# A change to a kernel

A Trainium2 kernel in raw Bass. Each change is traced through the code before it is run; then its result is given, and at the end why.

## The inputs

From the reference program:

~~~python
D_MODEL = 1024
BATCH = 1
SEQ = 512
DEPTH = 2
N_MIXERS = 2
CONV_CHANNELS = D_MODEL
CONV_WIDTH = 31
HEAD_DIM = 64
HEADS_PER_GROUP = 4
DILATION_PAIRS = ((128, 1), (512, 4), (2048, 16))
N_GROUPS = len(DILATION_PAIRS)
N_HEADS = N_GROUPS * HEADS_PER_GROUP
D_ATTN = N_HEADS * HEAD_DIM
N_BUCKETS = 32
REL_MAX_DISTANCE = 2048
D_FF = -(-8 * D_MODEL // (3 * 256)) * 256
EPS = 1e-6
N_CONV_LAYERS = (DEPTH + 1) // 2
N_ATTN_LAYERS = DEPTH // 2
NEG_INF = -1e30
DEPTH_2 = 1
RET_HEADS = 8
DSA_HEADS = 8
RET_WIDTH = RET_HEADS * HEAD_DIM
DSA_WIDTH = DSA_HEADS * HEAD_DIM
MIX_WIDTH = RET_WIDTH + DSA_WIDTH
IDX_HEADS = 8
IDX_DIM = 64
TOPK_MAX = 256
RET_CHUNK = 128
Q_BLOCK = 128
D_FF_2 = 2816
CONV_WIDTH_2 = 3
ROPE_THETA = 10000.0
IN_SIZES = (RET_WIDTH, RET_WIDTH, RET_WIDTH, RET_WIDTH,
            DSA_WIDTH, HEAD_DIM, HEAD_DIM,
            IDX_HEADS * IDX_DIM, IDX_DIM, IDX_HEADS)
_drawn_inputs = setup_inputs
def setup_inputs(seed=0):
    out = dict(first_inputs(seed))
    for name, value in second_inputs(seed + 1).items():
        if name != "x":
            out[name + "_2"] = value
    return out
def setup_inputs(seed=0):
    import zlib
    import numpy as np
    out = dict(_drawn_inputs(seed))
    spreads = {}
    factors = {'conv_b_pw1': 2.685,
     'conv_ln_b': 3.103,
     'mix_norm_post_2': 3.507,
     'ffn_norm_pre_2': 3.483,
     'ffn_norm_post_2': 5.084,
     'conv_b_2': 7.058}
    for name, (base, spread) in spreads.items():
        noise = np.random.default_rng([zlib.crc32(name.encode()), seed]).standard_normal(out[name].shape)
        drawn = base * np.exp(spread * noise) if base else spread * noise
        out[name] = __import__('jax').numpy.asarray(drawn.astype(out[name].dtype))
    for name, factor in factors.items():
        out[name] = (out[name] * factor).astype(out[name].dtype)
    return out
~~~

## The kernel

This version passes the check below. Parts that the changes do not touch are left out, as marked.

~~~python
import concourse.bass as bass
from concourse import mybir
from concourse.alu_op_type import AluOpType as ALU
from contextlib import ExitStack
F32 = mybir.dt.float32
F32R = mybir.dt.float32r
ACT = mybir.ActivationFunctionType
AX = mybir.AxisListType
P = 128
SEQ = 512
D_MODEL = 1024
DT = D_MODEL // P
CONV_WIDTH = 31
FF_TILES = 22
FF_HALF = FF_TILES // 2
EPS = 1e-6
COLS = 256
UNIT_K = FF_HALF
FIRST_COLS = DT // 2 * COLS
# ... lines 20 to 25 left out
VECS = [("norm_mix0", 8), ("norm_mix1", 8), ("norm_ffn0", 8), ("norm_ffn1", 8), ("final", 8),
        ("b_pw1", 16), ("w_dw", CONV_WIDTH * 8), ("b_dw", 8), ("ln_g", 8), ("ln_b", 8), ("b_pw2", 8),
        ("mix_pre", 8), ("mix_post", 8), ("ffn_pre", 8), ("ffn_post", 8), ("conv3_w", 3 * 44), ("conv3_b", 44), ("masks", 8)]
MIX0, FFN0, MIX1, FFN1, FINAL, MIX_POST, FFN_PRE, FFN_POST = range(8)
# ... lines 30 to 41 stand in the diff
BUCKETS = 32
NEG = -1e30
# ... lines 44 to 66 stand in the diff
        if 2 * t < GROUP_HEADS:
            jobs.append((t, [(0, 0, 128, [0]), (1, 128, 256, [0, 1])]))
            jobs.append((t, [(2, 0, 256, [1, 2]), (3, 256, 256, [2, 3])]))
        else:
            jobs.append((t, [(b, 128 * b, 128, [b]) for b in range(4)]))
# ... lines 72 to 87 left out
INP_KINDS = ["kv", "iq", "iq", "aq", "aq", "rk", "rq", "rv", "rk", "rq", "rv", "rg", "rg"]
# ... lines 89 to 91 left out
SLOTS = 16
# ... lines 93 to 102 left out
SUM0_AT, SPREAD0_AT = SLOTS + 2, SLOTS + 6
class Layer:
    def __init__(self, name, n, kt, base):
        self.name, self.n, self.kt, self.base = name, n, kt, base
class At:
    def __init__(self, c, i=None):
        self.c, self.i = c, i
    def v(self, mult=1, add=0):
        if self.i is None:
            return mult * self.c + add
        return self.i * (2 * mult) + (mult * self.c + add)
    def plus(self, n):
        return At(self.c + n, self.i)
    def half(self, mult, add):
        if self.i is None:
            return mult * (self.c // 2) + add
        return self.i * mult + (mult * (self.c // 2) + add)
    @property
    def parity(self):
        return self.c % 2
# ... lines 123 to 134 left out
def build(nc, a, out):
    layers, base = {}, 0
# ... lines 137 to 141 left out
    kts = [l.kt for l in order for _ in range(l.n)]
# ... lines 143 to 147 left out
    with ctx:
        top = [(nc.sbuf_base + 31) // 32 * 32]
        def sb(name, shape, dt=F32, at=None):
            size = 4
            for s in shape[1:]:
                size *= s
            size = (size + 31) // 32 * 32
            if at is None:
                at = top[0]
                top[0] += size
            return nc.alloc_sbuf_tensor_at(name, shape, dt, offset=at)
        X = sb("X", [P, DT, SEQ])
        h_at = top[0]
        H_hi = sb("H_hi", [P, DT, SEQ], F32R)
        H_lo = sb("H_lo", [P, DT, SEQ], F32R)
        w_at = top[0]
        W_raw = [sb(f"W_raw{b}", [P, UNIT_K * COLS]) for b in range(2)]
# ... lines 165 to 170 left out
        R = sb("R", [P, SEQ])
        STD = sb("STD", [P, SEQ])
        ss_at = top[0]
        SSUM = sb("SSUM", [P, SEQ])
        SQ = sb("SQ", [P, 2, SEQ])
        T_g = sb("T_g", [P, SEQ])
        T_u = sb("T_u", [P, SEQ])
        T_act = sb("T_act", [P, SEQ])
        T_hid = sb("T_hid", [P, SEQ])
        FG = sb("FG", [P, DT])
        STD4 = sb("STD4", [P, 4])
        R4 = sb("R4", [P, 4])
        warm = sb("warm", [P, 2])
        arena = (top[0] + 127) // 256 * 256 + 128
        HID_hi = sb("HID_hi", [P, FF_HALF, SEQ], F32R, at=arena)
        HID_lo = sb("HID_lo", [P, FF_HALF, SEQ], F32R, at=arena + FF_HALF * SEQ * 4)
        PADDED = SEQ + CONV_WIDTH - 1 + 2
        U = sb("U", [P, DT, PADDED], at=arena)
        CV = sb("CV", [P, DT, SEQ], at=arena + 2 * FF_HALF * SEQ * 4)
# ... lines 190 to 211 left out
        AQ = sb("AQ", [P, 4, SEQ], at=arena)
        RQK = sb("RQK", [P, 8, SEQ], at=arena + 8192)
        RVT = sb("RVT", [P, 4, SEQ], at=arena + 24576)
        IQ = sb("IQ", [P, 4, SEQ], at=arena + 32768)
        OA = sb("OA", [P, 4, SEQ], at=arena + 32768)
        E2 = sb("E2", [P, 2, SEQ], at=arena + 40960)
        CS = sb("CS", [P, 2, SEQ], at=arena + 45056)
# ... lines 219 to 223 left out
        ISC = sb("ISC", [P, 3, SEQ], at=arena + 59392)
# ... lines 225 to 232 left out
        NEGMAX = sb("NEGMAX", [P, 2, 2], at=arena + 69824)
        DEN = sb("DEN", [P, 2, 2], at=arena + 69856)
        RDEN = sb("RDEN", [P, 2, 2], at=arena + 69888)
# ... lines 236 to 246 stand in the diff
        LN_SQ = [SQ[:, 0, :], SQ[:, 1, :], T_u[:], T_act[:]]
        FIRST_SQ = [SSUM[:], SQ[:, 0, :], SQ[:, 1, :], T_g[:], T_u[:], T_act[:], T_hid[:], R[:]]
        bias_scratch = nc.dram_tensor("bias_scratch", (P, 12, DIAG), F32, kind="Internal").ap()
        bias_rows = nc.dram_tensor("bias_rows", (12, DIAG), F32, kind="Internal").ap()
        PS = [ctx.enter_context(nc.psum_tensor(f"PS{i}", [P, SEQ], F32)) for i in range(8)]
        AUX = PS[4:8]
        def vec(name, j, n=1):
            o = vec_at[name]
            if isinstance(j, At):
                return vecs[:, bass.ds(j.v(1, o), 1)]
            return vecs[:, o + j:o + j + 1]
        ident, ones, swap, dup, dupswap, headsum = (cmat[:, i, :] for i in range(6))
# ... lines 259 to 265 left out
        def tokens(ap, blk):
            return ap[:, blk * P:(blk + 1) * P]
# ... lines 268 to 283 left out
        def sem(name):
            return ctx.enter_context(nc.semaphore(name))
        x_in = [sem(f"x_in{i}") for i in range(4)]
        vec_in = sem("vec_in")
# ... lines 288 to 290 left out
        raw_in = [sem(f"raw_in{b}") for b in range(2)]
        gain_in = sem("gain_in")
        first_in = sem("first_in")
        first_lo = sem("first_lo")
        w_hi = sem("w_hi")
# ... lines 296 to 301 stand in the diff
        sq_made = sem("sq_made")
        ss_made = sem("ss_made")
        stat_ready = sem("stat_ready")
        std_made = sem("std_made")
        r_made = sem("r_made")
        r_ps = sem("r_ps")
        r_copied = sem("r_copied")
        act_scaled = sem("act_scaled")
        pool_tap = sem("pool_tap")
# ... lines 311 to 313 left out
        gate_in = sem("gate_in")
        gate_act = sem("gate_act")
        hid_made = sem("hid_made")
# ... lines 317 to 323 stand in the diff
        ln_sum_ready = sem("ln_sum_ready")
        xc_made = sem("xc_made")
        xc_sq = sem("xc_sq")
# ... lines 327 to 426 left out
        conv_pe = sem("conv_pe")
        conv_pe_taken = sem("conv_pe_taken")
# ... lines 429 to 436 left out
        def _(sp):
# ... lines 438 to 452 left out
            def swap_halves(j):
                r = ROPE_UNITS.index(j)
                for i in range(2):
                    sp.wait_ge(raw_made, 2 * r + 3 + i)
                    if r:
                        sp.wait_ge(rope_made, 2 * r - 1 + i)
                    src = T4[2 * (j % 2) + i]
                    for q in range(4):
                        o = q + 1 - 2 * (q % 2)
                        sp.dma_start(TS[i][32 * q:32 * q + 32, :], src[32 * o:32 * o + 32, :]).then_inc(sw_in[i], 16)
            def decay(t):
                if t < 2:
                    sp.wait_ge(isc_made, 21)
# ... lines 466 to 477 stand in the diff
                if k == 0:
                    with sp.Fori(0, L.n // 2 - 1) as i:
                        load(L, a[L.name], At(2, i))
                        load(L, a[L.name], At(3, i))
                    continue
# ... lines 483 to 520 left out
        def _(pe):
            def after(made, base):
                return lambda k: (made, base + k + 1)
            def product(b, kt, half, k, x_hi, x_lo, bank=None, first=0, last=None):
                dst = PS[2 * b + half if bank is None else bank]
# ... lines 526 to 561 left out
            def token_sum(n):
                pe.wait_ge(std_made, n)
                for part in range(3):
                    if part == 0:
                        pe.wait_ge(ss_made, SS_BASE[n] + SS_ADDS[n])
                    else:
                        pe.wait_ge(sq_made, 8 * n + 6 + part)
                    src = (SSUM, SQ[:, 0, :], SQ[:, 1, :])[part]
                    for b in range(4):
# ... lines 571 to 580 stand in the diff
                    last = nc.tensor.matmul(tokens(bank, b), R4[:, b:b + 1].to_broadcast([P, P]), ident, start=True, stop=True)
                last.then_inc(made, 1)
            def linear(name, x_hi=H_hi, x_lo=H_lo, ready=None, norm=None, beside_last=None):
# ... lines 584 to 600 left out
            def conv_tap(n):
                m, t = PE_TAPS[n]
                p = [x for x, _ in PE_TILES].index(m)
                c, x = n // CHUNK, n % CHUNK
                if n == 0:
# ... lines 606 to 622 stand in the diff
                if k == DT // 2:
                    pe.wait_ge(w_lo, 1)
                pe.wait_ge(h_lo_made, k + 1)
                for half in range(2):
                    last = product(0, L.kt, half, k, H_hi, H_lo)
                    if k == L.kt - 1:
                        last.then_inc(acc_ready, 1)
            for j in range(1, L.n):
                pe.wait_ge(w_lo, j + 1)
                if j >= 2:
                    pe.wait_ge(acc_free, j - 1)
                for half in range(2):
                    for k in range(L.kt):
# ... lines 636 to 662 stand in the diff
                    pe.wait_ge(xc_made, DT + 1)
                else:
                    pe.wait_ge(xc_sq, m + 1)
                nc.tensor.matmul(PS[1][:], ones, LN_SQ[m % 4], start=(n == 0), stop=(n == len(LN_SUMS) - 1)).then_inc(ln_var_ready, 1)
            linear("pw2", HID_hi, HID_lo, ready=after(ln_lo_made, 0))
            def three_units(L):
                pe.wait_ge(w_lo, L.base + 2)
# ... lines 670 to 983 left out
        def split_hi(act, L, j):
            u = j.plus(L.base + 2)
            if u.i is None and u.c >= units:
                return
            kt = L.kt if u.i is not None else kts[u.c]
            hi_of(act, u, kt)
        def hi_of(act, u, kt):
            b = u.parity
            n = kt * COLS
            act.wait_ge(raw_in[b], u.half(16, 16))
            if u.i is not None or u.c >= 2:
                act.wait_ge(acc_ready, u.v(2, -2))
# ... lines 996 to 1003 stand in the diff
                if warms[0]:
                    act.wait_ge(warmed, warms[0])
                nc.scalar.activation(warm[:, 0:1], epst[:], function).then_inc(warmed, 1)
                warms[0] += 1
            def h_hi(n, gain, m):
                if n:
                    act.wait_ge(x_ready, m.v(1, X_BASE[n] + 1))
                if n == FFN0 and m.i is None and m.c == 0:
                    act.wait_ge(rows_out, 16)
                dst = H_hi[:, bass.ds(m.v(), 1), :].rearrange("p o n -> p (o n)")
                src = X[:, bass.ds(m.v(), 1), :].rearrange("p o n -> p (o n)")
                scale = vec(gain, m) if gain is not None else FG[:, bass.ds(m.v(), 1)]
                nc.scalar.activation(dst, src, ACT.Copy, scale=scale).then_inc(h_hi_made, 1)
            def square(n, m, src=None):
# ... lines 1018 to 1027 left out
                dst = SSUM[:] if first else SQ[:, m.parity, :]
                nc.scalar.activation(dst, src, ACT.Square).then_inc(sq_made, 1)
                if n == FINAL:
                    dst = SSUM2[:] if first else SQ2[:, m.parity, :]
                    if m.i is not None or m.c >= 3:
                        act.wait_ge(ssum2, m.v(1, -2))
                    nc.scalar.activation(dst, src, ACT.Square, scale=vec("final", m)).then_inc(ssum2_sq, 1)
            def token_std(n):
                act.wait_ge(stat_ready, n + 1)
                nc.scalar.activation(STD4[:], AUX[0][:, 0:4], ACT.Sqrt, bias=epst[:], scale=1.0 / D_MODEL).then_inc(std_made, 1)
            def std(n):
                act.wait_ge(stat_ready, n + 1)
# ... lines 1040 to 1062 stand in the diff
            L = layers["pw1"]
            act.wait_ge(eps_set, 2)
            def take_conv():
                act.wait_ge(conv_pe, PE_ENDS[0])
                m = PE_TILES[0][0]
# ... lines 1068 to 1075 stand in the diff
                nc.scalar.activation(TAP[k % len(TAP)], U[:, m, t:t + SEQ], ACT.Copy,
                                     scale=vec("w_dw", t * DT + m)).then_inc(act_scaled, 1)
            def conv_hi(p):
                m = PE_TILES[p][0]
                act.wait_ge(glu_made, m + 1)
                if p >= 2:
                    act.wait_ge(conv_pe, PE_ENDS[p - 2])
                n = SEQ + CONV_WIDTH - 1
                nc.scalar.activation(UP_hi[:, p % 2, 0:n], U[:, m, 0:n], ACT.Copy).then_inc(u_hi, 1)
# ... lines 1085 to 1136 stand in the diff
            act.wait_ge(fvec_made, 3)
            act.dma_start(bias_rows.rearrange("(g h) d -> h g d", h=GROUP_HEADS), fvec[:]).then_inc(rows_out, 16)
            warm_table(ACT.Sqrt)
# ... lines 1140 to 1177 left out
            def last_hi(part):
                u = At(layers["wout"].base + layers["wout"].n + 1)
                n = kts[u.c] * COLS // 2
                if part == 0:
                    act.wait_ge(raw_in[u.parity], u.half(16, 16))
                    act.wait_ge(acc_ready, u.v(2, -2))
                cols = slice(part * n, part * n + n)
                nc.scalar.activation(W_hi[u.parity][:, cols], W_raw[u.parity][:, cols], ACT.Copy).then_inc((w_half, w_hi)[part], 1)
            def gate_steps(name, norm=None):
                L, q0 = layers[name], gu_base[name]
                def step(j):
# ... lines 1189 to 1195 stand in the diff
            def hid_hi(j, q0):
                act.wait_ge(hid_made, j.v(1, q0 + 1))
                dst = HID_hi[:, bass.ds(j.v(), 1), :].rearrange("p o n -> p (o n)")
                nc.scalar.activation(dst, T_hid[:], ACT.Copy).then_inc(hid_hi_made, 1)
# ... lines 1200 to 1205 left out
            def load_bias():
                act.wait_ge(scr_out, 16)
                t = bias_scratch.tensor
                def diagonals(h, rows, n):
                    return bass.AP(t, h * DIAG + rows - 1, [[12 * DIAG - 1, rows], [DIAG, GROUP_HEADS], [1, n]])
# ... lines 1211 to 1406 left out
            def conv_gate_steps(name, j0, norm=None):
                L, q0 = layers[name], gu_base[name]
                def step(j):
                    if norm is None or j.i is not None or j.c != 1:
                        split_hi(act, L, j)
                    if j.i is None and j.c == 0 and norm is not None:
                        token_std(norm)
                        split_hi(act, L, At(1))
                        act.wait_ge(r_ps, TOKEN_NORMS.index(norm) + 1)
                        nc.scalar.activation(R[:], AUX[1][:], ACT.Copy).then_inc(r_copied, 1)
                    q = q0 - 44
                    for i, y in enumerate((T_g, T_u)):
# ... lines 1419 to 1425 stand in the diff
            conv_gate_steps("gu2a", 0, norm=FFN_PRE)
            add_steps("dn2a")
            conv_gate_steps("gu2b", 11)
            y_squares("dn2b", FFN_POST)
            token_std(FFN_POST)
            for m in range(DT - POOL_LAST, DT):
                act.wait_ge(sq_made, 8 * FFN_POST + m + 1)
# ... lines 1433 to 1442 left out
        def _(pool):
# ... lines 1444 to 1447 left out
            def add_square(n, m):
                if m.i is None and (m.c == 0 or m.c > SS_ADDS[n]):
                    return
                pool.wait_ge(sq_made, m.v(1, 8 * n + 1))
                if m.i is not None or m.c >= 2:
                    pool.wait_ge(ss_made, m.v(1, SS_BASE[n] - 1))
                nc.gpsimd.tensor_tensor(SSUM[:], SSUM[:], SQ[:, m.parity, :], ALU.add).then_inc(ss_made, 1)
                if n == FINAL:
                    pool.wait_ge(ssum2_sq, m.v(1, 1))
                    if m.i is not None or m.c >= 2:
# ... lines 1458 to 1495 stand in the diff
            taps(2)
            def add_squares(norm):
                for m in range(DT):
# ... lines 1499 to 1501 left out
            pool.wait_ge(std_made, MIX1 + 1)
# ... lines 1503 to 1506 left out
            def rope(j):
                r = ROPE_UNITS.index(j)
                dst = {"iq": IQ, "rq": RQK, "rk": RQK, "aq": AQ}[INP_KINDS[j]]
# ... lines 1510 to 1544 left out
            for m in range(DT):
                add_square(FFN_PRE, At(m))
            nc.gpsimd.memset(GP[:, :, 0:2], 0.0).then_inc(pads_set, 1)
            add_squares(FFN_POST)
            pool.wait_ge(r_copied, COPIED_NORMS.index(FFN_POST) + 1)
            for n in range(POOL_LAST):
# ... lines 1551 to 1561 stand in the diff
                hi = H_hi[:, bass.ds(m.v(), 1), :].rearrange("p o n -> p (o n)").bitcast(F32)
                src = X[:, bass.ds(m.v(), 1), :].rearrange("p o n -> p (o n)")
                scale = vec(gain, m) if gain is not None else FG[:, bass.ds(m.v(), 1)]
                nc.vector.scalar_tensor_tensor(out=dst, in0=src, scalar=scale, in1=hi, op0=ALU.mult,
                                               op1=ALU.subtract).then_inc(h_lo_made, 1)
            def rms(n):
                dve.wait_ge(std_made, n + 1)
                nc.vector.reciprocal(R[:], STD[:]).then_inc(r_made, 1)
                dve.wait_ge(r_made, n + 1)
            def split_lo(L, j):
                u = j.plus(L.base + 2)
                if u.i is None and u.c >= units:
                    return
                lo_of(u, L.kt if u.i is not None else kts[u.c])
            def lo_of(u, kt):
                b = u.parity
                n = kt * COLS
# ... lines 1579 to 1606 stand in the diff
            todo = [(m, t) for m in DVE_TILES for t in range(CONV_WIDTH)]
            taken_steps = [0]
            def conv(count, upto):
                while count and todo and todo[0][0] < upto:
                    m, t = todo.pop(0)
                    acc = AUX[2 + t % 2][:]
                    w = vec("w_dw", t * DT + m)
                    src = U[:, m, t:t + SEQ]
                    if t >= 2:
                        dve.wait_ge(conv_step, taken_steps[0] - 1)
                    if t == 0:
                        i = nc.vector.tensor_scalar(acc, src, w, vec("b_dw", m), ALU.mult, ALU.add)
                    elif t == 1:
                        i = nc.vector.tensor_scalar(acc, src, w, None, ALU.mult)
                    else:
                        dst = CV[:, m, :] if t == CONV_WIDTH - 1 else acc
                        i = nc.vector.scalar_tensor_tensor(out=dst, in0=src, scalar=w, in1=acc, op0=ALU.mult, op1=ALU.add)
                    i.then_inc(conv_step, 1)
                    taken_steps[0] += 1
                    count -= 1
                    if t == CONV_WIDTH - 1:
                        dve.wait_ge(conv_step, taken_steps[0])
                        nc.vector.tensor_tensor(CV[:, m, :], CV[:, m, :], AUX[3][:], ALU.add).then_inc(conv_made, 1)
                        dve.wait_ge(conv_made, MADE.index(m) + 1)
# ... lines 1631 to 1637 stand in the diff
                dve.wait_ge(u_hi, p + 1)
                n = SEQ + CONV_WIDTH - 1
                nc.vector.tensor_tensor(UP_lo[:, p % 2, 0:n], U[:, m, 0:n], UP_hi[:, p % 2, 0:n].bitcast(F32),
                                        ALU.subtract).then_inc(u_lo, 1)
            dve.wait_ge(w_parts, 1)
            nc.vector.tensor_tensor(tap_lo[:], vecs[:, vec_at["w_dw"]:vec_at["w_dw"] + CONV_WIDTH * DT],
                                    tap_hi[:].bitcast(F32), ALU.subtract).then_inc(w_parts, 1)
            nc.vector.tensor_tensor(FG[:], vecs[:, vec_at["final"]:vec_at["final"] + DT],
# ... lines 1646 to 1685 stand in the diff
                                               op0=ALU.mult, op1=ALU.add).then_inc(xc_made, 1)
            dve.wait_ge(xc_sq, LN_PAIR + 2)
# ... lines 1688 to 1690 left out
            nc.vector.reciprocal(T_g[:], STD[:]).then_inc(ln_r, 1)
# ... lines 1692 to 1727 left out
            def gate_steps(name, norm=None):
                L, q0 = layers[name], gu_base[name]
# ... lines 1730 to 2207 left out
    pw1 = g["conv_w_pw1"][0]
# ... lines 2209 to 2215 left out
    at = {"q": 0, "k": 768, "v": 1536}
# ... lines 2217 to 2251 left out
~~~

## The check

Each version is built for the chip and then run in the instruction-level simulator with its race detector on. The run must end, and the outputs must be finite and agree with the reference within bounds. A version can fail by a data race, a semaphore race, a deadlock, NaN or inf, wrong values, a read of memory that it has not written, or a refusal by the build. The simulator fills memory that was never written with NaN and refuses most reads of bytes that still belong to an earlier tile.

## Change 1, to the kernel above

~~~diff
--- before.py
+++ after.py
@@ -30,12 +30,12 @@
 X_BASE = {FFN0: 0, MIX1: 8, FFN1: 16, FINAL: 24, FFN_PRE: 40}
 H_BASE = {MIX0: 0, FFN0: 8, MIX1: 16, FFN1: 24, FINAL: 32, FFN_PRE: 40}
 Y_BASE = {MIX_POST: 0, FFN_POST: 8}
-SS_ADDS = [7, 7, 7, 7, 7, 5, 7, 5]
+SS_ADDS = [0, 7, 7, 7, 7, 5, 7, 5]
 POOL_LAST = 2
 LN_PAIR = 4
 LN_SUMS = [m for m in range(DT) if m != LN_PAIR + 1]
 TOKEN_NORMS = [MIX0, MIX_POST, FFN_PRE, FFN_POST]
-COPIED_NORMS = [MIX0, FFN_PRE, FFN_POST]
+COPIED_NORMS = [FFN_PRE, FFN_POST]
 SS_BASE = [sum(SS_ADDS[:n]) for n in range(8)]
 HD = 64
 GROUP_HEADS = 4
@@ -44,23 +44,22 @@
 DIAG = 384
 TOPK = 128
 RET_HEADS = 8
-PE_TILES = [(1, 0), (5, 22), (7, 5)]
+PE_TILES = [(4, 0), (6, 8)]
 PE_TAPS = [(m, t) for m, t0 in PE_TILES for t in range(t0, CONV_WIDTH)]
 PE_ENDS = [n + 1 for n, (m, t) in enumerate(PE_TAPS) if t == CONV_WIDTH - 1]
-DVE_TILES = [0, 3, 4, 6]
-DVE_TAPS = [5, 8, 9, 16, 16, 16, 16]
-POOL_TILES = [(2, CONV_WIDTH), (5, 22), (7, 5)]
-POOL_TAPS = [(m, t) for m, end in POOL_TILES for t in range(end)]
-POOL_ENDS = [n + 1 for n, (m, t) in enumerate(POOL_TAPS) if (m, t + 1) in POOL_TILES]
-SCALED = [n for n, (m, t) in enumerate(POOL_TAPS) if t]
-CHUNK = 6
+DVE_TILES = [0, 2, 3, 7]
+DVE_TAPS = [12] * 7
+POOL_TILES = [(1, CONV_WIDTH), (5, CONV_WIDTH), (6, 8)]
+POOL_STEPS = [(m, t) for m, end in POOL_TILES for t in range(end + 1)]
+POOL_ENDS = [n + 1 for n, (m, t) in enumerate(POOL_STEPS) if (m, t) in POOL_TILES]
+SCALED = [n for n, (m, t) in enumerate(POOL_STEPS) if t >= 2 and (m, t) not in POOL_TILES]
+CHUNK, CHUNK_BUFS = 6, 4
 CHUNKS = (len(PE_TAPS) + CHUNK - 1) // CHUNK
-FIRST_TAP, TAPS_INSIDE = 64, 32
-CHUNK_AT = {g: c for c, g in enumerate([40, 46, 52] + [FIRST_TAP + 2 * CHUNK * (c - 2) for c in range(3, 8)])}
-TAKE_AT = FIRST_TAP + 2 * PE_ENDS[0] + 1
-SCALED_AT = [50 + 3 * k // 2 for k in range(30)] + [101 + 3 * k // 2 for k in range(18)]
-MEAN_POOL = [0, 2, 3, 1, 4]
-MADE = [0, 3, 4, 5, 6, 7]
+PRODUCTS_WITH = 8
+CHUNKS_WITH = {0: [0, 1], 2: [2], 4: [3]}
+MEAN_POOL = [0, 1, 2, 3]
+MEAN_PE = [4, 5, 7, 6]
+MADE = [0, 2, 3, 7, 6]
 def dilated_jobs():
     jobs = []
     for t in range(6):
@@ -236,11 +235,16 @@
         A2 = [sb(f"A2{i}", [P, SEQ], at=w_at + 11264 * i + 8192) for i in range(2)]
         RF = sb("RF", [P, SEQ], at=w_at + 11264 * 4 + 8192)
         TS = [sb(f"TS{i}", [P, SEQ], at=w_at + 11264 * (2 + i) + 8192) for i in range(2)]
-        TAP = [SQ[:, 0, :], SQ[:, 1, :], STD[:], T_hid[:]]
+        TAP = [SQ[:, 0, :], SQ[:, 1, :], STD[:], T_hid[:], T_u[:], R[:]]
+        TAP += [sb(f"TAP{i}", [P, SEQ], at=arena + 32256 + 2048 * i)[:] for i in range(5)]
+        CV2 = sb("CV2", [P, SEQ], at=arena + 32256 + 2048 * 5)
+        GATE = [T_act, T_g]
         UP_hi = sb("UP_hi", [P, 2, PADDED], F32R, at=arena + 17408)
         UP_lo = sb("UP_lo", [P, 2, PADDED], F32R, at=arena + 21760)
         D_hi = [sb(f"D_hi{i}", [P, CHUNK, P], F32R, at=w_at + 11264 * i + 8192) for i in range(3)]
+        D_hi.append(sb("D_hi3", [P, CHUNK, P], F32R, at=arena + 26112))
         D_lo = [sb(f"D_lo{i}", [P, CHUNK, P], F32R, at=w_at + 11264 * (3 + i) + 8192) for i in range(3)]
+        D_lo.append(sb("D_lo3", [P, CHUNK, P], F32R, at=arena + 26112 + 3072))
         tap_hi = sb("tap_hi", [P, CONV_WIDTH * DT], F32R, at=arena + 68352)
         tap_lo = sb("tap_lo", [P, CONV_WIDTH * DT], F32R, at=arena + 69344)
         T4 = [T_g, T_u, T_act, T_hid]
@@ -296,6 +300,7 @@
         w_lo = sem("w_lo")
         acc_ready = sem("acc_ready")
         acc_free = sem("acc_free")
+        glu_made = acc_free
         x_ready = sem("x_ready")
         h_hi_made = sem("h_hi_made")
         h_lo_made = sem("h_lo_made")
@@ -317,7 +322,7 @@
         hid_hi_made = sem("hid_hi_made")
         hid_lo_made = sem("hid_lo_made")
         pads_set = sem("pads_set")
-        glu_made = sem("glu_made")
+        xn_made = sem("xn_made")
         conv_step = sem("conv_step")
         conv_made = sem("conv_made")
         ln_sum = sem("ln_sum")
@@ -466,12 +471,11 @@
                 else:
                     sp.wait_ge(rd_made, 8 * (t - 1))
                 sp.dma_start((SQ, DEC)[t % 2][:], a["decay"][:, 2 * t:2 * t + 2, :]).then_inc(d_in[t % 2], 16)
+            for i in (0, 2):
+                sp.dma_start(X[:, 2 * i:2 * i + 2, :], a["x"][:, 2 * i:2 * i + 2, :]).then_inc(x_in[i], 16)
             sp.dma_start(vecs[:, 0:DT], a["vecs"][:, 0:DT]).then_inc(gain_in, 16)
             sp.dma_start(W_raw[0][:, 0:FIRST_COLS], a["pw1"][0][:, 0:FIRST_COLS]).then_inc(first_in, 16)
-            for i in range(4):
-                sp.dma_start(X[:, 2 * i:2 * i + 2, :], a["x"][:, 2 * i:2 * i + 2, :]).then_inc(x_in[i], 16)
-                if i == 0:
-                    sp.dma_start(W_raw[0][:, FIRST_COLS:2 * FIRST_COLS], a["pw1"][0][:, FIRST_COLS:2 * FIRST_COLS]).then_inc(raw_in[0], 16)
+            sp.dma_start(W_raw[0][:, FIRST_COLS:2 * FIRST_COLS], a["pw1"][0][:, FIRST_COLS:2 * FIRST_COLS]).then_inc(raw_in[0], 16)
             load(order[0], a["pw1"], At(1))
             sp.dma_start(vecs[:, DT:n_vec], a["vecs"][:, DT:n_vec]).then_inc(vec_in, 16)
             for k, L in enumerate(order):
@@ -571,10 +575,12 @@
                         last = nc.tensor.matmul(AUX[0][:, b:b + 1], tokens(src, b), ones[:, 0:1],
                                                 start=(part == 0 and b == 0), stop=(part == 2 and b == 3))
                 last.then_inc(stat_ready, 1)
-            def first_sum():
-                pe.wait_ge(ss_made, SS_ADDS[MIX0])
-                for b in range(4):
-                    last = nc.tensor.matmul(AUX[0][:, b:b + 1], tokens(SSUM, b), ones[:, 0:1], start=(b == 0), stop=(b == 3))
+            def first_sums():
+                for m in range(DT):
+                    pe.wait_ge(sq_made, m + 1)
+                    for b in range(4):
+                        last = nc.tensor.matmul(AUX[0][:, b:b + 1], tokens(FIRST_SQ[m], b), ones[:, 0:1],
+                                                start=(m == 0 and b == 0), stop=(m == DT - 1 and b == 3))
                 last.then_inc(stat_ready, 1)
             def token_spread(bank, made):
                 for b in range(4):
@@ -606,17 +612,17 @@
                     pe.wait_ge(std_made, 1)
                 if n in (0, *PE_ENDS):
                     pe.wait_ge(u_lo, p + 1)
-                    pe.wait_ge(r_copied, COPIED_NORMS.index(MIX0) + 1)
-                    if p == 2:
-                        pe.wait_ge(conv_pe_taken, 1)
                 if x == 0:
                     pe.wait_ge(diag_made, c + 1)
-                d_hi, d_lo = D_hi[c % 3][:, x, :], D_lo[c % 3][:, x, :]
+                d_hi, d_lo = D_hi[c % CHUNK_BUFS][:, x, :], D_lo[c % CHUNK_BUFS][:, x, :]
                 x_hi, x_lo = UP_hi[:, p % 2, t:t + SEQ], UP_lo[:, p % 2, t:t + SEQ]
                 nc.tensor.matmul(AUX[p % 2][:], d_hi, x_hi, start=n in (0, *PE_ENDS), stop=False)
                 nc.tensor.matmul(AUX[p % 2][:], d_hi, x_lo, start=False, stop=False)
                 nc.tensor.matmul(AUX[p % 2][:], d_lo, x_hi, start=False, stop=t == CONV_WIDTH - 1).then_inc(conv_pe, 1)
             L = layers["pw1"]
+            first_sums()
+            pe.wait_ge(r_made, MIX0 + 1)
+            token_spread(AUX[1], r_ps)
             for k in range(L.kt):
                 if k == 0:
                     pe.wait_ge(first_lo, 1)
@@ -636,27 +642,22 @@
                         last = product(j % 2, L.kt, half, k, H_hi, H_lo)
                         if k == L.kt - 1:
                             last.then_inc(acc_ready, 1)
-                        g = SLOTS * j + 8 * half + k
-                        if g == SUM0_AT:
-                            first_sum()
-                        if g == SPREAD0_AT:
-                            pe.wait_ge(r_made, MIX0 + 1)
-                            token_spread(AUX[1], r_ps)
-                        if g >= FIRST_TAP and g % 2 == 0:
-                            conv_tap((g - FIRST_TAP) // 2)
-            for n in range(TAPS_INSIDE, len(PE_TAPS)):
+            for n in range(len(PE_TAPS)):
                 conv_tap(n)
-                if n == 55:
+                if n == 24:
                     bias_products()
             pe.wait_ge(acc_free, L.n)
             pe.wait_ge(ln_sum, len(MEAN_POOL) - 1)
             nc.tensor.matmul(PS[0][:], ones, SSUM[:], start=True, stop=False)
-            pe.wait_ge(conv_made, MADE.index(5) + 1)
-            nc.tensor.matmul(PS[0][:], ones, CV[:, 5, :], start=False, stop=False)
-            pe.wait_ge(conv_made, MADE.index(6) + 1)
-            nc.tensor.matmul(PS[0][:], ones, CV[:, 6, :], start=False, stop=False)
-            pe.wait_ge(conv_made, MADE.index(7) + 1)
-            nc.tensor.matmul(PS[0][:], ones, CV[:, 7, :], start=False, stop=True).then_inc(ln_sum_ready, 1)
+            for m in MEAN_PE:
+                if m == 4:
+                    pe.wait_ge(conv_pe_taken, 1)
+                elif m == 5:
+                    pe.wait_ge(pool_tap, POOL_ENDS[1])
+                else:
+                    pe.wait_ge(conv_made, MADE.index(m) + 1)
+                last = nc.tensor.matmul(PS[0][:], ones, CV[:, m, :], start=False, stop=(m == MEAN_PE[-1]))
+            last.then_inc(ln_sum_ready, 1)
             pe.wait_ge(fvec_made, 3)
             for n, m in enumerate(LN_SUMS):
                 if m == LN_PAIR:
@@ -996,8 +997,9 @@
             nc.scalar.activation(W_hi[b][:, 0:n], W_raw[b][:, 0:n], ACT.Copy).then_inc(w_hi, 1)
         @block.scalar
         def _(act):
+            act.dma_start(X[:, 2:4, :], a["x"][:, 2:4, :]).then_inc(x_in[1], 16)
             act.dma_start(cmat[:, 0:2, :], a["cmat"][:, 0:2, :]).then_inc(const_in, 16)
-            act.wait_ge(gain_in, 16)
+            act.dma_start(X[:, 6:8, :], a["x"][:, 6:8, :]).then_inc(x_in[3], 16)
             act.wait_ge(eps_set, 2)
             warms = [0]
             def warm_table(function):
@@ -1040,23 +1042,26 @@
                 nc.scalar.activation(STD[:], AUX[0][:], ACT.Sqrt, bias=epst[:], scale=1.0 / D_MODEL).then_inc(std_made, 1)
             def first_square(m):
                 nc.scalar.activation(FIRST_SQ[m], X[:, m, :], ACT.Square).then_inc(sq_made, 1)
+            def normed_hi(m):
+                act.wait_ge(xn_made, m + 1)
+                nc.scalar.activation(H_hi[:, m, :], CV[:, m, :], ACT.Copy, scale=vec("norm_mix0", m)).then_inc(h_hi_made, 1)
             warm_table(ACT.Sqrt)
+            for m in range(DT):
+                if m % 2 == 0:
+                    act.wait_ge(x_in[m // 2], 16)
+                first_square(m)
+            token_std(MIX0)
             act.wait_ge(first_in, 16)
             nc.scalar.activation(W_hi[0][:, 0:FIRST_COLS], W_raw[0][:, 0:FIRST_COLS], ACT.Copy).then_inc(w_half, 1)
-            for m in range(0, DT, 2):
-                if m == 2:
+            act.wait_ge(gain_in, 16)
+            for m in range(DT):
+                if m == 3:
                     act.wait_ge(raw_in[0], 16)
                     nc.scalar.activation(W_hi[0][:, FIRST_COLS:2 * FIRST_COLS], W_raw[0][:, FIRST_COLS:2 * FIRST_COLS],
                                          ACT.Copy).then_inc(w_hi, 1)
-                act.wait_ge(x_in[m // 2], 16)
-                h_hi(MIX0, "norm_mix0", At(m))
-                h_hi(MIX0, "norm_mix0", At(m + 1))
-                if m >= 2:
-                    first_square(m - 2)
-                    first_square(m - 1)
-            hi_of(act, At(1), kts[1])
-            first_square(DT - 2)
-            first_square(DT - 1)
+                normed_hi(m)
+                if m == 5:
+                    hi_of(act, At(1), kts[1])
             act.wait_ge(vec_in, 16)
             act.dma_start(cmat[:, 2:9, :], a["cmat"][:, 2:9, :]).then_inc(const2_in, 16)
             nc.scalar.activation(tap_hi[:], vecs[:, vec_at["w_dw"]:vec_at["w_dw"] + CONV_WIDTH * DT], ACT.Copy).then_inc(w_parts, 1)
@@ -1068,8 +1073,8 @@
                 nc.scalar.activation(CV[:, m, :], AUX[0][:], ACT.Identity, bias=vec("b_dw", m)).then_inc(conv_pe_taken, 1)
             def scaled_tap(k):
                 n = SCALED[k]
-                m, t = POOL_TAPS[n]
-                if t == 1:
+                m, t = POOL_STEPS[n]
+                if t == 2:
                     act.wait_ge(glu_made, m + 1)
                 if k >= len(TAP):
                     act.wait_ge(pool_tap, SCALED[k - len(TAP)] + 1)
@@ -1085,52 +1090,47 @@
             def diagonals(c):
                 if c == 0:
                     act.wait_ge(w_parts, 2)
-                if c >= 3:
-                    act.wait_ge(conv_pe, CHUNK * (c - 2))
+                if c >= CHUNK_BUFS:
+                    act.wait_ge(conv_pe, CHUNK * (c - CHUNK_BUFS + 1))
                 for x, (m, t) in enumerate(PE_TAPS[CHUNK * c:CHUNK * (c + 1)]):
                     for dst, tap in ((D_hi, tap_hi), (D_lo, tap_lo)):
                         w = tap[:, t * DT + m:t * DT + m + 1].bitcast(F32)
-                        last = nc.scalar.activation(dst[c % 3][:, x, :], ident, ACT.Copy, scale=w)
+                        last = nc.scalar.activation(dst[c % CHUNK_BUFS][:, x, :], ident, ACT.Copy, scale=w)
                 last.then_inc(diag_made, 1)
             def glu_gate(j):
-                act.wait_ge(gate_in, j + 1)
-                nc.scalar.activation(T_act[:], T_g[:], ACT.Sigmoid, bias=vec("b_pw1", At(DT + j))).then_inc(gate_act, 1)
-            def beside_pw1(g):
-                j, s = divmod(g, SLOTS)
-                if s == 0:
-                    if j == 1:
-                        token_std(MIX0)
-                        warm_table(ACT.Sigmoid)
-                        act.wait_ge(r_ps, TOKEN_NORMS.index(MIX0) + 1)
-                        nc.scalar.activation(R[:], AUX[1][:], ACT.Copy).then_inc(r_copied, 1)
-                        split_hi(act, L, At(0))
-                    glu_gate(j - 1)
-                    if j > 1:
-                        split_hi(act, L, At(j - 1))
-                    if j - 1 in (1, 5):
-                        conv_hi((j - 1) // 4)
-                if g in CHUNK_AT:
-                    diagonals(CHUNK_AT[g])
-                if g == TAKE_AT:
-                    take_conv()
-                if g in SCALED_AT:
-                    scaled_tap(SCALED_AT.index(g))
+                act.wait_ge(acc_ready, 2 * j + 2)
+                if j >= 2:
+                    act.wait_ge(glu_made, j - 1)
+                nc.scalar.activation(GATE[j % 2][:], PS[2 * (j % 2) + 1][:], ACT.Sigmoid, bias=vec("b_pw1", At(DT + j))).then_inc(gate_act, 1)
+            scaled = [0]
+            def scaled_taps(count):
+                for k in range(scaled[0], min(scaled[0] + count, len(SCALED))):
+                    scaled_tap(k)
+                    scaled[0] = k + 1
             def take_bias(g):
                 act.wait_ge(fvec_ps, g + 1)
                 nc.scalar.activation(fvec[:, g, :], PS[1 + g][0:GROUP_HEADS, 0:DIAG], ACT.Copy).then_inc(fvec_made, 1)
-            for g in range(SLOTS, SLOTS * L.n):
-                beside_pw1(g)
-            glu_gate(L.n - 1)
-            conv_hi(2)
+            warm_table(ACT.Sigmoid)
+            for j in range(L.n):
+                glu_gate(j)
+                if j < L.n - 1:
+                    split_hi(act, L, At(j))
+                if j:
+                    scaled_taps(PRODUCTS_WITH // 2)
+                if j - 1 in (4, 6):
+                    conv_hi((j - 1) // 2 - 2)
+                for c in CHUNKS_WITH.get(j, []):
+                    diagonals(c)
+                if j:
+                    scaled_taps(PRODUCTS_WITH // 2)
             act.dma_start(onehot[:], a["onehot"]).then_inc(tab_in, 16)
             act.dma_start(table[0:BUCKETS, :], a["rel_bias"]).then_inc(tab_in, 16)
-            for k in range(len(SCALED_AT), len(SCALED) - 4):
-                scaled_tap(k)
-            diagonals(8)
-            for k in range(len(SCALED) - 4, len(SCALED)):
-                scaled_tap(k)
-            diagonals(9)
-            diagonals(10)
+            for c in range(CHUNK_BUFS, CHUNKS):
+                diagonals(c)
+                scaled_taps(5)
+                if CHUNK * (c - CHUNK_BUFS + 1) > PE_ENDS[0] - CHUNK and CHUNK * (c - CHUNK_BUFS) <= PE_ENDS[0] - CHUNK:
+                    take_conv()
+            scaled_taps(len(SCALED))
             split_hi(act, L, At(L.n - 1))
             for g in range(3):
                 take_bias(g)
@@ -1189,7 +1189,7 @@
                     split_hi(act, L, j)
                     if j.i is None and j.c == 0 and norm is not None:
                         std(norm)
-                    act.wait_ge(gate_in, j.v(1, 8 + q0 + 1))
+                    act.wait_ge(gate_in, j.v(1, q0 + 1))
                     nc.scalar.activation(T_act[:], T_g[:], ACT.Silu).then_inc(gate_act, 1)
                     hid_hi(j, q0)
                 steps(act, L.n, step, first=1, last=2)
@@ -1419,7 +1419,7 @@
                         act.wait_ge(g3_in, j.v(2, 2 * q + 1 + i))
                         nc.scalar.activation(y[:], GP[:, i, 2:SEQ + 2], ACT.Identity, scale=vec("conv3_w", j.plus(88 + 22 * i + j0)),
                                              bias=vec("conv3_b", j.plus(22 * i + j0))).then_inc(c3_y, 1)
-                    act.wait_ge(gate_in, j.v(1, 8 + q0 + 1))
+                    act.wait_ge(gate_in, j.v(1, q0 + 1))
                     nc.scalar.activation(T_act[:], T_g[:], ACT.Silu).then_inc(gate_act, 1)
                     hid_hi(j, q0)
                 steps(act, L.n, step, first=1 if norm is None else 3, last=2)
@@ -1458,38 +1458,39 @@
                         pool.wait_ge(ssum2, m.v(1, -1))
                     nc.gpsimd.tensor_tensor(SSUM2[:], SSUM2[:], SQ2[:, m.parity, :], ALU.add).then_inc(ssum2, 1)
             L = layers["pw1"]
-            pool.wait_ge(stat_ready, 1)
             def taps(x):
                 m, end = POOL_TILES[x]
-                for n in range(POOL_ENDS[x] - end, POOL_ENDS[x]):
-                    t = POOL_TAPS[n][1]
-                    if t == 0:
-                        pool.wait_ge(vec_in, 16)
-                        pool.wait_ge(glu_made, m + 1)
-                        nc.gpsimd.tensor_scalar(CV[:, m, :], U[:, m, 0:SEQ], vec("w_dw", m), vec("b_dw", m),
-                                                ALU.mult, ALU.add).then_inc(pool_tap, 1)
+                for n in range(POOL_ENDS[x] - end - 1, POOL_ENDS[x]):
+                    t = POOL_STEPS[n][1]
+                    acc = CV2[:] if t % 2 else CV[:, m, :]
+                    if t < 2:
+                        if t == 0:
+                            pool.wait_ge(vec_in, 16)
+                            pool.wait_ge(glu_made, m + 1)
+                            pool.wait_ge(pool_tap, n)
+                        nc.gpsimd.tensor_scalar(acc, U[:, m, t:t + SEQ], vec("w_dw", t * DT + m), (vec("b_dw", m), None)[t],
+                                                ALU.mult, *((ALU.add,), ())[t]).then_inc(pool_tap, 1)
+                        continue
+                    if t == end:
+                        pool.wait_ge(pool_tap, n)
+                        nc.gpsimd.tensor_tensor(CV[:, m, :], CV[:, m, :], CV2[:], ALU.add).then_inc(pool_tap, 1)
                         continue
                     k = SCALED.index(n)
                     pool.wait_ge(act_scaled, k + 1)
-                    pool.wait_ge(pool_tap, n)
-                    nc.gpsimd.tensor_tensor(CV[:, m, :], CV[:, m, :], TAP[k % len(TAP)], ALU.add).then_inc(pool_tap, 1)
+                    pool.wait_ge(pool_tap, n - 1)
+                    nc.gpsimd.tensor_tensor(acc, acc, TAP[k % len(TAP)], ALU.add).then_inc(pool_tap, 1)
             def mean_add(i):
                 m = MEAN_POOL[i]
-                if m == 1:
-                    pool.wait_ge(conv_pe_taken, 1)
-                else:
-                    pool.wait_ge(conv_made, MADE.index(m) + 1)
+                pool.wait_ge(conv_made, MADE.index(m) + 1)
                 pool.wait_ge(ln_sum, i - 1)
                 nc.gpsimd.tensor_tensor(SSUM[:], SSUM[:], CV[:, m, :], ALU.add).then_inc(ln_sum, 1)
             taps(0)
             pool.wait_ge(conv_made, 1)
             pool.wait_ge(pool_tap, POOL_ENDS[0])
-            nc.gpsimd.tensor_tensor(SSUM[:], CV[:, 0, :], CV[:, 2, :], ALU.add).then_inc(ln_sum, 1)
+            nc.gpsimd.tensor_tensor(SSUM[:], CV[:, 0, :], CV[:, 1, :], ALU.add).then_inc(ln_sum, 1)
             mean_add(2)
             taps(1)
             mean_add(3)
-            mean_add(4)
-            pool.wait_ge(ln_sum, len(MEAN_POOL) - 1)
             pool.wait_ge(acc_ready, 2 * (L.base + L.n))
             nc.gpsimd.memset(table[BUCKETS:BUCKETS + 1, :], NEG).then_inc(pads_set, 1)
             pool.wait_ge(pads_set, 2)
@@ -1551,11 +1552,10 @@
                 m = DT - POOL_LAST + n
                 pool.wait_ge(act_scaled, len(SCALED) + n + 1)
                 nc.gpsimd.tensor_tensor(Y[:, m, :], Y[:, m, :], R[:], ALU.mult).then_inc(pool_tap, 1)
-                pool.wait_ge(pool_tap, len(POOL_TAPS) + n + 1)
+                pool.wait_ge(pool_tap, len(POOL_STEPS) + n + 1)
                 nc.gpsimd.tensor_tensor(X[:, m, :], X[:, m, :], Y[:, m, :], ALU.add).then_inc(x_pool, 1)
         @block.vector
         def _(dve):
-            dve.wait_ge(gain_in, 16)
             def h_lo(n, gain, m):
                 dve.wait_ge(h_hi_made, m.v(1, H_BASE[n] + 1))
                 dst = H_lo[:, bass.ds(m.v(), 1), :].rearrange("p o n -> p (o n)")
@@ -1579,28 +1579,33 @@
                 dve.wait_ge(w_hi, u.v(1, 1))
                 nc.vector.tensor_tensor(W_lo[b][:, 0:n], W_raw[b][:, 0:n], W_hi[b][:, 0:n].bitcast(F32),
                                         ALU.subtract).then_inc(w_lo, 1)
+            def normed(m):
+                if m == 0:
+                    dve.wait_ge(r_ps, TOKEN_NORMS.index(MIX0) + 1)
+                nc.vector.tensor_tensor(CV[:, m, :], X[:, m, :], AUX[1][:], ALU.mult).then_inc(xn_made, 1)
+            def normed_lo(m):
+                dve.wait_ge(h_hi_made, m + 1)
+                nc.vector.scalar_tensor_tensor(out=H_lo[:, m, :], in0=CV[:, m, :], scalar=vec("norm_mix0", m),
+                                               in1=H_hi[:, m, :].bitcast(F32), op0=ALU.mult, op1=ALU.subtract).then_inc(h_lo_made, 1)
+            dve.wait_ge(std_made, MIX0 + 1)
+            nc.vector.reciprocal(R4[:], STD4[:]).then_inc(r_made, 1)
+            for m in range(4):
+                dve.wait_ge(x_in[m], 16)
+            normed(0)
+            normed(1)
             dve.wait_ge(w_half, 1)
             nc.vector.tensor_tensor(W_lo[0][:, 0:FIRST_COLS], W_raw[0][:, 0:FIRST_COLS],
                                     W_hi[0][:, 0:FIRST_COLS].bitcast(F32), ALU.subtract).then_inc(first_lo, 1)
-            def first_add(m):
-                dve.wait_ge(sq_made, m + 1)
-                if m >= 2:
-                    dve.wait_ge(ss_made, m - 1)
-                nc.vector.tensor_tensor(SSUM[:], SSUM[:], FIRST_SQ[m], ALU.add).then_inc(ss_made, 1)
+            dve.wait_ge(gain_in, 16)
             for m in range(DT):
-                h_lo(0, "norm_mix0", At(m))
-                if m in (3, 5):
-                    for n in range(max(m - 4, 0) + 1, m - 1):
-                        first_add(n)
-                if m == 1:
+                normed_lo(m)
+                if m < DT - 2:
+                    normed(m + 2)
+                if m == 3:
                     dve.wait_ge(w_hi, 1)
                     nc.vector.tensor_tensor(W_lo[0][:, FIRST_COLS:2 * FIRST_COLS], W_raw[0][:, FIRST_COLS:2 * FIRST_COLS],
                                             W_hi[0][:, FIRST_COLS:2 * FIRST_COLS].bitcast(F32), ALU.subtract).then_inc(w_lo, 1)
-            first_add(4)
-            first_add(5)
             lo_of(At(1), kts[1])
-            first_add(6)
-            first_add(7)
             dve.wait_ge(vec_in, 16)
             L = layers["pw1"]
             HALO = CONV_WIDTH - 1
@@ -1631,7 +1636,7 @@
             def conv_join(p):
                 m = PE_TILES[p][0]
                 dve.wait_ge(conv_pe, PE_ENDS[p])
-                dve.wait_ge(pool_tap, POOL_ENDS[p])
+                dve.wait_ge(pool_tap, POOL_ENDS[p + 1])
                 nc.vector.tensor_tensor(CV[:, m, :], CV[:, m, :], AUX[p % 2][:], ALU.add).then_inc(conv_made, 1)
             def conv_lo(p):
                 m = PE_TILES[p][0]
@@ -1646,40 +1651,19 @@
                                     vecs[:, vec_at["mix_pre"]:vec_at["mix_pre"] + DT], ALU.mult).then_inc(fg_made, 1)
             dve.wait_ge(pads_set, 1)
             for j in range(L.n):
-                u = At(L.base + j)
-                if j == 0:
-                    dve.wait_ge(std_made, MIX0 + 1)
-                    nc.vector.reciprocal(R4[:], STD4[:]).then_inc(r_made, 1)
-                    dve.wait_ge(r_copied, COPIED_NORMS.index(MIX0) + 1)
-                dve.wait_ge(acc_ready, u.v(2, 2))
-                b = u.parity
-                if j:
-                    dve.wait_ge(gate_act, j)
-                nc.vector.tensor_tensor(T_g[:], PS[2 * b + 1][:], R[:], ALU.mult).then_inc(gate_in, 1)
-                if j:
-                    dve.wait_ge(glu_made, j)
-                nc.vector.tensor_tensor(T_u[:], PS[2 * b][:], R[:], ALU.mult).then_inc(acc_free, 1)
+                dve.wait_ge(acc_ready, 2 * (L.base + j) + 2)
                 dve.wait_ge(gate_act, j + 1)
-                dve.wait_ge(acc_free, j + 1)
-                nc.vector.scalar_tensor_tensor(out=U[:, j, HALO:HALO + SEQ], in0=T_u[:], scalar=vec("b_pw1", j),
-                                               in1=T_act[:], op0=ALU.add, op1=ALU.mult).then_inc(glu_made, 1)
+                nc.vector.scalar_tensor_tensor(out=U[:, j, HALO:HALO + SEQ], in0=PS[2 * (j % 2)][:], scalar=vec("b_pw1", j),
+                                               in1=GATE[j % 2][:], op0=ALU.add, op1=ALU.mult).then_inc(glu_made, 1)
                 if j < L.n - 1:
-                    if j:
-                        dve.wait_ge(glu_made, j + 1)
-                        conv(4, j + 1)
                     split_lo(L, At(j))
-                    if j in (1, 5):
-                        conv_lo(j // 4)
-                    if j == 0:
-                        dve.wait_ge(glu_made, 1)
-                    conv(DVE_TAPS[j] - (4 if j else 0), j + 1)
+                    dve.wait_ge(glu_made, j + 1)
+                    conv(DVE_TAPS[j], j + 1)
+                if j - 1 in (4, 6):
+                    conv_lo((j - 1) // 2 - 2)
             dve.wait_ge(glu_made, L.n)
-            conv(1, DT)
-            conv_lo(2)
-            conv(20, DT)
+            conv(len(todo), DT)
             conv_join(1)
-            conv(len(todo), DT)
-            conv_join(2)
             dve.wait_ge(ln_sum_ready, 1)
             for m in range(DT):
                 nc.vector.scalar_tensor_tensor(out=CV[:, m, :], in0=PS[0][:], scalar=-1.0 / D_MODEL, in1=CV[:, m, :],
~~~

### Trace

1. The diff, in order.
- Constants: `SS_ADDS[0]` 0; `COPIED_NORMS` loses MIX0; new PE, DVE and Pool tile lists; `POOL_STEPS` with a closing step per tile; `CHUNK_BUFS` 4; `PRODUCTS_WITH = 8`.
- SBUF: `TAP` grows to 11 buffers; adds `CV2`, `GATE`, `D_hi3`, `D_lo3`.
- Semaphores: `glu_made = acc_free`; new `xn_made`.
- SP: x loads 0 and 2 go first; loads 1 and 3 move to the scalar queue.
- PE: `first_sums` and the spread precede pw1; conv taps follow pw1; `MEAN_PE` sums.
- Scalar: squares first, then `normed_hi`; new pw1 loop with `scaled_taps`; `gate_in` targets lose 8.
- Pool: two accumulators, `CV[:, m, :]` and `CV2`; shorter mean.
- DVE: `normed`, `normed_lo`; gated product straight from PSUM; new joins.

2. Memory. `PADDED` = 512+30+2 = 544, so U takes 8·544·4 = 17408 bytes. UP_hi ends at 21760 and UP_lo at 26112. D_hi3 is 6·128·4 = 3072 and ends at 29184; D_lo3 ends at 32256. Five taps end at 42496 and CV2 at 44544. CV starts at 2·11·512·4 = 45056. The new buffers do not overlap their printed neighbours.

3. Front section. The scalar engine writes `FIRST_SQ[m]`; PE waits `sq_made` m+1 for each. `token_std` waits `stat_ready` 1, and DVE waits `std_made` 1 and increments `r_made`. PE spreads into AUX[1], and DVE waits `r_ps` before `normed(0)`. Is there a cycle between `normed` and `normed_hi`? DVE makes 0 and 1, then waits `w_half`, which the scalar engine increments before its first `xn_made` wait. `normed_lo(0)` needs `h_hi_made` 1, supplied after `xn_made` 1; then `normed(2)` follows. At m=3 DVE waits `w_hi` 1, placed on the scalar engine before `normed_hi(3)`. At m=7 both streams end. No cycle. DVE waits all four `x_in` before reading X. The PE wait on `const_in` would be in lines left out.

4. Operands. `normed` has one PSUM input, AUX[1]. The gated product has PSUM in0 and SBUF GATE in1. The Trainium skill's PSUM page permits one PSUM tensor input per VectorE instruction. The outputs are in SBUF, and Pool touches only SBUF. Legal.

5. Bank reuse in pw1. The scalar engine reads PS[2b+1] after `acc_ready` 2j+2. DVE reads PS[2b] after `gate_act` j+1 and increments `glu_made`, which is `acc_free`. PE for j≥2 waits `acc_free` j-1, so both banks have been read. GATE[j%2] is rewritten after `glu_made` j-1, which covers the product of j-2. Ordered.

6. PE taps. `PE_TAPS` has 31 for tile 4 and 23 for tile 6, so 54; `PE_ENDS` = [31, 54] and there are 9 chunks. `diagonals(4)` waits `conv_pe` 6, the end of chunk 0. `diagonals(8)` waits 30, the end of chunk 4. AUX[0] starts after `std_made` 1. AUX[1] starts after `u_lo` 2, which DVE issues after its AUX[1] reads. The slot counts agree.

7. Pool steps. Tile 1 has t=0..31, n=0..31; tile 5 has n=32..63; tile 6 has t=0..8, n=64..72. `POOL_ENDS` = [32, 64, 73]. `SCALED` takes n=2..30 (29 entries, k=0..28), n=34..62 (k=29..57) and n=66..71 (k=58..63). Hence `SCALED[29]` = 34, which is `(m, t) = (5, 2)`.

8. Can `scaled_taps` reach a tile whose product does not exist yet? The printed lines of `scaled_tap` are:
`if t == 2:` then `act.wait_ge(glu_made, m + 1)`.
For k=0 this is `glu_made` 2; for k=29 it is `glu_made` 6; for k=58 it is 7. The loop makes two calls of `PRODUCTS_WITH // 2` = 4 at each j≥1:
- j=1: k=0..3 and 4..7. k=0 needs `glu_made` 2; `glu_gate(1)` has already run, so DVE can supply it.
- j=2: k=8..15. k=11 waits `pool_tap` ≥ SCALED[0]+1 = 3, which Pool supplies from tap 0.
- j=3: k=16..23.
- j=4: first call k=24..27; then `CHUNKS_WITH[4]` runs `diagonals(3)` with no `conv_pe` wait; second call k=28..31.
At j=4, k=28 is n=30, still tile 1. The next, k=29, is tile 5 with t=2 and waits `glu_made` ≥ 6.

9. Who can bring `glu_made` to 6 at that point? It is the same semaphore as `acc_free`. In pw1 the printed DVE loop increments it once per j, in the product into `U[:, j, ...]`. Value 6 comes from j=5. Before it, DVE executes `dve.wait_ge(gate_act, j + 1)`, so it needs `gate_act` 6. That comes from `glu_gate(5)`, issued by the scalar loop at j=5, after the second call at j=4. The scalar queue is strict FIFO by the Trainium skill's PSUM page, so `glu_gate(5)` cannot pass the waiting tap. With `glu_gate(4)` done, `glu_made` stops at 5.

10. Could another increment lift the count? `acc_free` of later layers comes after pw1 on DVE, behind its blocked wait. The DVE loop is printed whole, and its other increments are `w_lo`, `conv_step`, `conv_made` and `u_lo`. Could k=29 be reached later than counted? `scaled[0]` advances by exactly 4 per call, since 64 entries remain above the limit: 28 are done after the first call at j=4. The second call includes 29. The cycle is scalar k=29 → DVE product 5 → scalar `glu_gate(5)`.

11. Does the rest stall too? PE can finish unit 5 and then needs later weight splits; at j=7 it waits `acc_free` 6. Pool waits for `glu_made` 6 or earlier conv tiles. None of these breaks the cycle.

12. Remaining places. `conv_hi(0)` sits at j=5 and waits `glu_made` 5; `conv_hi(1)` sits at j=7 and waits 7; both follow available gates. `conv_join(1)` waits `POOL_ENDS[2]` = 73 and `conv_pe` 54. MEAN_POOL covers tiles 0, 1, 2, 3 and MEAN_PE covers 4, 5, 7, 6, all eight. The `gate_in` targets drop by the eight increments removed from pw1. No other fault is seen here.

13. Weighing. The printed front section closes, with no race found before j=4. The wait at k=29 is unsatisfiable on every schedule, since its producer needs a later instruction of the same scalar stream. The forecast is a deadlock in pw1 with `glu_made` at 5.

Verdict before the run: it deadlocks (chance of passing: 3 in 100).

### Result

The version deadlocked.

~~~text
DeadlockException: Deadlock detected!
simulate(): machine quiescent with 7 timeline(s) still parked — deadlock:
  Core 0: DVE waits for ACT, ACT waits for DVE.
  The program has branches, so an instruction said to be still to come may never run.
  Core 0: DVE is stuck at I-9723 (TensorScalarPtr, kernel.py:1656): gate_act (Sem133) is 5 and must be >= 6. ACT I-7067 (Activation, kernel.py:1104) would add 1, but comes 5 instructions after I-7059, where ACT is stuck; 34 more instructions would add to it.
  Core 0: ACT is stuck at I-7059 (EventSemaphore, just before kernel.py:1081): acc_free (Sem116) is 5 and must be >= 6. DVE I-9723 (TensorScalarPtr, kernel.py:1656) would add 1, but DVE is stuck at it; 92 more instructions would add to it.
  Core 0: PL is stuck at I-9097 (EventSemaphore, just before kernel.py:1486): conv_made (Sem140) is 1 and must be >= 2. DVE I-9732 (TensorTensor, kernel.py:1634) would add 1, but comes 5 instructions after I-9723, where DVE is stuck; 3 more instructions would add to it.
  Core 0: SP is stuck at I-12185 (FusedRegOps, just before kernel.py:449): w_lo (Sem114) is 7 and must be >= 8. DVE I-9725 (TensorTensor, kernel.py:1580) would add 1, but comes 1 instruction after I-9723, where DVE is stuck; 90 more instructions would add to it.
  Core 0: PE is stuck at I-1166 (EventSemaphore, just before kernel.py:533): w_lo (Sem114) is 7 and must be >= 8. DVE I-9725 (TensorTensor, kernel.py:1580) would add 1, but comes 1 instruction after I-9723, where DVE is stuck; 90 more instructions would add to it.
~~~

## Trying a fix

Steps 8 to 10 found it. ACT stands at `acc_free` 5, which is `glu_made`, wanting 6 for k=29; DVE stands at `gate_act` 5, wanting 6 from `glu_gate(5)`. The calls through j=4 may issue at most 29 scaled taps; `PRODUCTS_WITH` 8 issues 32, and 6 issues 24.

~~~diff
--- before.py
+++ after.py
@@ -56,5 +56,5 @@
 CHUNK, CHUNK_BUFS = 6, 4
 CHUNKS = (len(PE_TAPS) + CHUNK - 1) // CHUNK
-PRODUCTS_WITH = 8
+PRODUCTS_WITH = 6
 CHUNKS_WITH = {0: [0, 1], 2: [2], 4: [3]}
 MEAN_POOL = [0, 1, 2, 3]
~~~

The loop now issues 24 scaled taps through j=4 and 42 in all. Entry k=29 comes at j=5, after `glu_gate(5)`; k=58 comes after the loop. Fewer taps inside mean more beside the late diagonals: 62 are out before `diagonals(8)` waits for `conv_pe` 30, so Pool can finish tile 5, likely needed by `bias_products` after tap 24. The remaining risk is a race or count that the deadlock hid. Chance of passing: 76 in 100.

The patched version failed with a data race.

~~~text
RaceCondition: Serialization hazard (Pool instruction with Q7 core 2 writing SBUF partitions 32-47 then Pool instruction with Q7 core 0 writing SBUF partitions 32-47): the earlier instruction is Pool instruction #75 and engine Pool is only synchronized with Pool instructions through #73 when the current instruction issues; two Q7 cores both reading, or both writing, the same 16 SBUF partitions at the same time can corrupt data and hang the Pool engine (seen on trn2 hardware). Make the Pool engine wait for the earlier instruction's completion before it issues the current one.
Earlier instruction:
I-9195 :  PL TensorTensor wait:S[ln_sum]>=2 out=[dt.float32@SSUM_64_set:[[512, 128], [1, 512]]] in=[dt.float32@SSUM_64_set:[[512, 128], [1, 512]], dt.float32@CV_77_set+1536:[[4096, 128], [1, 512]]] op=AluOpType.add  update:S[ln_sum]++1
Current instruction:
[cut]
~~~

### A second try, on top of the first

The first try's deadlock is gone; this race is another fault that it hid. Instruction #75 is `mean_add(3)`: it waits `ln_sum` 2 and adds `CV[:, 3, :]` into `SSUM` over 128 partitions, so Q7 core 2 writes partitions 32-47. The message's current instruction is cut, but the next Pool write in the code is the memset of `table[BUCKETS:BUCKETS+1, :]`, which starts at partition 32, where cores are counted from 0. The wait on `acc_ready` between them orders PE, not Pool. The change deleted `pool.wait_ge(ln_sum, len(MEAN_POOL) - 1)` there together with `mean_add(4)`. `MEAN_POOL` now has four entries, and the first add, `mean_add(2)` and `mean_add(3)` bring `ln_sum` to 3, which the restored line waits for. After the memset the wait on `pads_set` 2 still stands; the other printed Pool instructions up to `taps(2)` start at partition 0.

~~~diff
--- before.py
+++ after.py
@@ -1492,4 +1492,5 @@
             taps(1)
             mean_add(3)
+            pool.wait_ge(ln_sum, len(MEAN_POOL) - 1)
             pool.wait_ge(acc_ready, 2 * (L.base + L.n))
             nc.gpsimd.memset(table[BUCKETS:BUCKETS + 1, :], NEG).then_inc(pads_set, 1)
~~~

The wait holds the memset until `mean_add(3)` has completed, which also lies behind the closing step of tile 5. Its target 3 is exactly what Pool has issued by then, so it adds no deadlock; PE waits for the same count. Nothing is written anew. The remaining risk is a third fault later on, in left-out users of the shared buffers or of the shifted counts, so confidence is good rather than full. Chance of passing: 78 in 100.

The patched version passed the check.

The run confirms that both cures hold together in the simulator; the patched version was not run on a chip. The restored wait cures the Pool hazard and no run shows that more order is needed. The first patch cures the cycle, but issues 42 scaled taps inside the pw1 loop instead of the planned 56, so it gives up part of that interleaving. The first forecast leaned on left-out lines for `bias_products`.

## Why change 1 failed

A wait may not need a later instruction of its own queue; this follows from the code and from the strict FIFO order of the ScalarE queue that step 9 names. Before the change, `SCALED_AT` put the first scaled tap of tile 5, k = 30, at slot 101, in j = 6, after `glu_gate(5)`. A chip would hang too, since the cycle lies in the program's own semaphores.

The message states it, and the Trainium skill's GPSIMD page says that consecutive Pool instructions are no barrier between the cores. The hazard is real on trn2. Before the change, the wait for all four `ln_sum` increments stood between the last full-width add and the memset.

The trace in hindsight. The forecast was right. Steps 8 and 9 decided it, and both hold. Step 11 is false in "PE can finish unit 5 and then needs later weight splits": `w_lo` is 7, so unit 6 can run too, and PE parks at `w_lo` ≥ 8 for j = 7, ahead of the `acc_free` 6 wait that the step names.

Step 2's "do not overlap their printed neighbours" is too wide: it compared only the buffers of the conv phase. The printed `HID_lo` runs from `arena` + 22528 to + 45056 and covers `D_hi3`, `D_lo3`, the five new taps and `CV2`, so those bytes are shared over time, and the order of their uses was not traced. Step 3 left `const_in` to left-out lines.

Step 12's "No other fault is seen here" missed the removed `pool.wait_ge(ln_sum, len(MEAN_POOL) - 1)`. The first try left it out and failed with a data race; with the line restored, the patched version passed. That pass supports, in the simulator, the front section that step 3 found closed and the shared bytes that step 2 left untraced.

To carry over. When a fixed number of instructions per trip is interleaved into a FIFO engine's loop, find the trip at which the list crosses to the next tile. Check that the tile's producer does not need a later instruction of the same queue. When a change removes a wait between two Pool instructions, compare their start partitions too.
